# A change to a kernel

A Trainium2 kernel in raw Bass. Each change is traced through the code before it is run; then its result is given, and at the end why.

## The inputs

From the reference program:

~~~python
D_MODEL = 1024
BATCH = 1
SEQ = 256
DEPTH = 2
PLE_DIM = 256
N_HEADS = 16
HEAD_DIM = 64
ATT_DIM = N_HEADS * HEAD_DIM
NSA_KV_HEADS = 4
NSA_KV_DIM = NSA_KV_HEADS * HEAD_DIM
CMP_BLOCK = 32
CMP_STRIDE = 16
CMP_HIDDEN = 256
SEL_BLOCK = 64
SEL_TOPN = 16
WINDOW = 512
NSA_Q_BLOCK = 64
NSA_PROJ = ATT_DIM + 6 * NSA_KV_DIM + 3 * N_HEADS
MOBA_KV_HEADS = 4
MOBA_KV_DIM = MOBA_KV_HEADS * HEAD_DIM
MOBA_BLOCK = 256
MOBA_TOPK = 3
MOBA_Q_BLOCK = 16
N_GROUPS = 4
EXPERTS_PER_GROUP = 8
N_EXPERTS = N_GROUPS * EXPERTS_PER_GROUP
TOPK_IN_GROUP = 2
D_EXPERT = 128
NORM_EPS = 1e-6
FORCED_SCORE = 1e9
DEPTH_2 = 1
D_MIX = D_MODEL
D_POOL = D_MIX // 2
D_ATTN = D_MIX - D_POOL
POOL_WINDOWS = (2, 4, 8, 16)
N_POOL_GROUPS = len(POOL_WINDOWS)
POOL_GROUP_DIM = D_POOL // N_POOL_GROUPS
N_HEADS_2 = D_ATTN // HEAD_DIM
DILATION_PAIRS = ((128, 1), (512, 4), (2048, 16))
Q_BLOCK = 128
D_PROJ_IN = D_POOL + 3 * D_ATTN
D_FF = 2816
N_MOD = 9
EPS = 1e-6
_drawn_inputs = setup_inputs
def setup_inputs(seed=0):
    out = dict(first_inputs(seed))
    for name, value in second_inputs(seed + 1).items():
        if name != "x":
            out[name + "_2"] = value
    return out
def setup_inputs(seed=0):
    import zlib
    import numpy as np
    out = dict(_drawn_inputs(seed))
    spreads = {}
    factors = {'ln_ple': 2.721,
     'a_ck_pos': 4.009,
     'k_norm_shared': 3.111,
     'b_q_norm': 2.934,
     'moe_b_expert': 3.181,
     'b_ada_2': 4.014,
     'g_ffn1_2': 8.0,
     'g_mix_2': 6.733,
     'pool_scale_2': 8.0,
     'g_ffn2_2': 8.0}
    for name, (base, spread) in spreads.items():
        noise = np.random.default_rng([zlib.crc32(name.encode()), seed]).standard_normal(out[name].shape)
        drawn = base * np.exp(spread * noise) if base else spread * noise
        out[name] = jnp.asarray(drawn.astype(out[name].dtype))
    for name, factor in factors.items():
        out[name] = (out[name] * factor).astype(out[name].dtype)
    return out
~~~

## The kernel

This version passes the check below. Parts that the changes do not touch are left out, as marked.

~~~python
import collections
import math
from contextlib import ExitStack
import numpy as np
import concourse.bass as bass
from concourse import mybir
ALU = mybir.AluOpType
ACT = mybir.ActivationFunctionType
F32 = mybir.dt.float32
F32R = mybir.dt.float32r
AX = mybir.AxisListType.X
P = 128
D = 1024
TT = 2
CH = 2048
RING = 6
NSEM = 8
WBUF = 3
AHEAD = 2
EPS = 1e-6
BIG = 1e30
FAR = -2.0 ** 100
# ... lines 23 to 25 left out
    at = 0
# ... lines 27 to 34 left out
NCOL = col_layout()
# ... lines 36 to 39 left out
    def up(self, name, *labels, by=1):
        self.count[name] += by
        for label in labels:
            self.value[label] = (self.handles[name], self.count[name])
        return self.handles[name]
    def restart(self):
        self.count, self.dry = {n: 0 for n in self.handles}, False
    def at(self, *label):
        if self.dry:
            return self.value.get(label, (self.handles["full"], 1))
        return self.value[label]
# ... lines 51 to 79 left out
def plan_stream(w):
# ... lines 81 to 137 left out
    chunks, loads, first = [], [], {}
# ... lines 139 to 150 left out
def program(nc, d, out, plan, first_chunk):
    with ExitStack() as ctx:
        def sb(name, shape, dt=F32):
            return ctx.enter_context(nc.sbuf_tensor(name, shape, dt))
        def ap(t, at, n, parts=P):
            return t[0:parts, at:at + n]
        ring = sb("ring", [P, RING, CH])
        wh = sb("wh", [P, WBUF, CH], F32R)
        wl = sb("wl", [P, WBUF, CH], F32R)
        H = sb("H", [P, TT, D])
        XN = sb("XN", [P, TT, D])
# ... lines 162 to 167 left out
        AR = sb("AR", [P, 11008])
# ... lines 169 to 172 left out
        KR = sb("KR", [P, 288], F32R)
        S = sb("S", [P, 640])
        iota = sb("iota", [P, 8])
        C = sb("C", [P, NCOL])
# ... lines 177 to 182 left out
        VBK = AR[:, 8960:9984].rearrange("p (a n) -> p a n", a=2)
        ND = AR[:, 10240:10496]
        routers = [n for n, (kind, width, *_) in enumerate(plan) if kind == "raw" and width == 288]
        split_no, splits_before, ada_no = {}, [], []
        for n, (kind, *_) in enumerate(plan):
            splits_before.append(len(split_no))
            if kind == "split":
                split_no[n] = len(split_no)
# ... lines 191 to 197 stand in the diff
        place = {}
        def ps(*key):
            return PS[place.get(key, 0)]
        def col(name, i=0, n=1):
            return C[:, COLS[name][0] + i:COLS[name][0] + i + n]
# ... lines 203 to 210 left out
        def two(v):
            return v.rearrange("p (a n) -> p a n", a=2)
        XNF = XN[:, :, :].rearrange("p a n -> p (a n)")
# ... lines 214 to 217 left out
        KV = two(ap(AR, 5888, 3072))
# ... lines 219 to 221 left out
        KK = [XNF[:, 1024 * i:1024 * i + 1024].rearrange("p (g n) -> p g n", g=4) for i in range(2)]
# ... lines 223 to 255 left out
        nsa_pairs = [[(h, KV[:, :, 768 + 512 * i + 64 * (h // 4):832 + 512 * i + 64 * (h // 4)]) for h in (2 * j, 2 * j + 1)] for j in range(8) for i in range(2)]
# ... lines 257 to 259 left out
        HID = ap(AR, 512, 1024).rearrange("p (j a n) -> p j a n", j=2, a=2)
# ... lines 261 to 274 left out
        MT = S[:, 584:632]
# ... lines 276 to 288 left out
        for name, n in (("L", 36), ("mg", 1), ("sg", 1), ("gx", 4), ("og", 4), ("g_eq", 4), ("g_t", 4), ("g_m", 1), ("sel", 32), ("x", 8),
# ... lines 290 to 292 left out
            v = two(R[:, at_:at_ + 2 * n])
            RV[name], at_ = v[:, :, 0] if n == 1 else v, at_ + 2 * n
        OFF = R[:, 1000:1004].rearrange("p (a n) -> p a n", a=2)
        RK = R[:, 1004:1016]
# ... lines 297 to 303 stand in the diff
                ada_due[stage, j] = [q // 4 for q in ada_quarters(stage, j - 1) if q % 4 == 3] if j else []
        POOLED = {"ffn1": (1,), "o2": (1,), "ffn2": ()}
        SHIFTED, WHOLE = ("ffn1", "mix2", "ffn2"), ("mix0", "nsa", "moba", "mixer")
        def h_labels(stage):
            return [("h", stage, t, hf) for t in range(TT) for hf in range(2)]
        def tensor_program(e):
            freed_by, turn_, held, chunk = {}, collections.Counter(), set(), [0]
# ... lines 311 to 328 left out
            def weights(halved=False):
                k = split_no[next_chunk()]
                e.wait_ge(*(at("wlo half", k) if halved else at("wlo", k)))
# ... lines 332 to 473 left out
            def attention(name, pairs, k, jo, ready, hooks={}, closing=None, behind={}, stage=None):
# ... lines 475 to 835 left out
            def moe(l, stage):
# ... lines 837 to 843 stand in the diff
                    for t in range(TT):
                        e.wait_ge(*at("kv", 0, t))
                    for u in range(2):
                        for t in range(TT):
                            v = KV[:, t, 256 * i + 128 * u:256 * i + 128 * u + 128]
                            ins = e.transpose(b[:, 256 * u + 128 * t:256 * u + 128 * t + 128], v, ID)
                    ins.then_inc(up("full", ("blk", i)))
                def first_layer(i, of=tuple(range(8))):
                    chunks = [raw(), raw()]
                    b = bank("fl", i, by=[("gelu", i)], of=of)
                    e.wait_ge(*at("bl", i))
                    for k in range(16):
                        r, c = chunks[k // 8][1].rearrange("p (t n) -> p t n", t=8), 64 * (k % 2)
                        ins = e.matmul(b[c:c + 64, 0:256], BL[i][:, k, :], r[:, k % 8, :], start=k < 2, stop=k >= 14, skip_group_check=True)
                    ins.then_inc(up("full", ("fl halves", i), *[("raw", c) for c, _ in chunks]))
                def turn_first_layer(i):
                    b = ps("fl", i)
                    e.wait_ge(*at("fl copy", i))
                    for j in range(2):
# ... lines 863 to 868 stand in the diff
                blocks(1)
# ... lines 870 to 874 left out
                w2 = two(col("w2k", 0, 128))
# ... lines 876 to 885 left out
                def second_layer():
# ... lines 887 to 893 left out
                    ins.then_inc(up("full", ("vc",)))
# ... lines 895 to 904 left out
                def compressed_and_values():
# ... lines 906 to 909 left out
                def turn_compressed(hf):
                    b = bank("pct", hf, by=[("pct", hf)], of=(0, 1, 2, 3))
                    e.wait_ge(*at("pc", hf))
                    for t in range(TT):
                        ins = e.transpose(b[0:120, tok(t)], CS[:, t, 8 * hf:8 * hf + 8, :].rearrange("p h n -> p (h n)"), ID)
                    ins.then_inc(up("full", ("pct_full", hf)))
                def closing(j, o):
                    e.wait_ge(*at("pct", j // 4))
                    e.wait_ge(*at("vb", 1))
                    return e.matmul(o[:, 0:256], VBK[0:120, j // 4, tok(j % 4)], PCT[:, 256 * (j // 4):256 * (j // 4) + 256],
                                    start=False, stop=True, skip_group_check=True)
                def keys(part, i):
                    g = 4 * (i % 2) + i // 4
                    return KS[part][:, g:g + 1, :].broadcast_to([P, 2, 256])
                def ready(i):
                    k = [("lo", ("kt", a), 0) for a in range(2)] if i == 0 else []
                    return k + ([("lo", ("qt", i // 8), i % 8)] if i % (4 if i >= 8 else 4) == 0 else [])
# ... lines 927 to 933 stand in the diff
                key_rows(1, 0)
# ... lines 935 to 939 left out
                def keys(part, i):
                    return KS[part][:, i // 2:i // 2 + 1, :].broadcast_to([P, 2, 256])
# ... lines 942 to 944 left out
                def late_heads(*js, of=(6,)):
                    turn_heads(("bt", 1), QN[:, :, 512:1024], js, [("bn", 1)], of)
                attention("moba", moba_pairs, keys, 0, ready,
                          {1: lambda: late_heads(0, 1, 2, 3, of=(6, 7)), 2: lambda: late_heads(4, 5), 3: lambda: late_heads(6, 7, of=(0, 1, 2, 3))}, stage="o1")
            def mixer(stage):
# ... lines 950 to 966 left out
                e.wait_ge(*at("ag"))
# ... lines 968 to 1001 left out
        class Ahead:
# ... lines 1003 to 1005 left out
            def due(self, ahead):
                n, out = self.taken, []
                self.taken += 1
                while self.next < len(self.order) and self.next <= n + ahead:
                    c = self.order[self.next]
                    if c in split_no:
                        if split_no[c] - WBUF >= splits_before[self.order[n]]:
                            break
                        out.append(c)
                    self.next += 1
                return out
# ... lines 1017 to 1019 left out
        def scalar_program(e):
            chunks = Ahead()
# ... lines 1022 to 1028 left out
            def take(times=1, ahead=AHEAD):
                for _ in range(times):
                    split(chunks.due(ahead))
            def split_half(n, x, b):
                k = split_no[n]
                h, r = (v.rearrange("p (b x n) -> p b x n", b=b, x=2)[:, :, x, :] for v in (wh[:, k % WBUF, :], ring[:, n % RING, :]))
                if x == 0:
                    e.wait_ge(*at("land", n))
                    if k >= WBUF:
                        e.wait_ge(*at("used", k - WBUF))
                e.activation(h, r, ACT.Copy, scale=1.0).then_inc(up("whi", ("whi", k) if x else ("whi half", k)))
# ... lines 1040 to 1116 left out
            def attention(name, pairs, jo, hooks={}, splits=()):
                n = len(pairs)
                for i in range(n + 3):
                    if i < n:
                        mn, sm, _ = stat(i)
                        if i >= 3:
                            e.wait_ge(*at("tu", name, i - 3, 1))
                        for t in (1, 0):
                            o, w = p_of(i, t), 256 if t else 128
                            src = two(ps("s", name, i, t)[:, 0:2 * w])
                            e.wait_ge(*at("mn", name, i, t))
                            for u in range(2):
                                ins = e.activation(o[:, u, :], src[:, u, :], ACT.Exp, scale=1.0, bias=mn[:, t, u:u + 1], accum_out=sm[:, t, u:u + 1])
                            ins.then_inc(up("act", ("ex", name, i, t)))
                    if i in hooks:
                        hooks[i]()
                    if 2 <= i < n + 2:
                        m = i - 2
                        for u in range(2):
                            if m >= 2:
                                e.wait_ge(*at("va", name, m - 2, u))
                            e.wait_ge(*at("tu", name, m, u))
                            e.activation(PT[2 * (m % 2) + u], ps("tu", name, m, u)[:, 0:384], ACT.Copy, scale=1.0).then_inc(up("act", ("pt", name, m, u)))
                    if i >= 3:
                        if (i - 2) % BRANCHES[name] == 0:
                            j = pairs[i - 3][0][0] // 2
# ... lines 1143 to 1152 stand in the diff
                        for hf in range(2):
                            e.wait_ge(*at("adasum", part, hf))
                            e.activation(GTB[:, part // 3 % 2, half(hf)], ps("ada", part, hf)[:, :], ACT.Copy,
                                         scale=1.0 if part == 5 else 0.5).then_inc(up("act", ("gate", part, hf)))
            def gated(name, n, l):
# ... lines 1158 to 1163 left out
                def turn_hidden(j):
# ... lines 1165 to 1167 left out
                    e.activation(HT[:, j % 2, 0, :], ps("tn", name, j)[:, :], ACT.Copy, scale=1.0).then_inc(up("act", ("hth", name, j)))
# ... lines 1169 to 1182 left out
            def moe(l, stage):
# ... lines 1184 to 1186 left out
                name, gain = f"moe{l}", col(f"ffn{l}", 0, 8)
# ... lines 1188 to 1206 left out
            def experts(l):
                name = f"moe{l}"
                gain = col(f"ffn{l}", 0, 8)
# ... lines 1210 to 1297 left out
            def nsa():
# ... lines 1299 to 1310 left out
                split(chunks.one())
                e.wait_ge(*at("rs", "mix0"))
                for t in range(TT):
                    e.wait_ge(*at("pj", "kv0", t))
                    e.activation(KV[:, t, half(0)], ps("pj", "kv0", t)[:, :], ACT.Copy, scale=rs(t)).then_inc(up("act", ("kv", 0, t)))
                e.wait_ge(*at("rows", "mix0"))
# ... lines 1317 to 1322 stand in the diff
                    for t in range(TT):
                        b = ps("pj", f"kv{c}", t)
                        e.wait_ge(*at("pj", f"kv{c}", t))
                        e.activation(KV[:, t, half(c)], b[:, :], ACT.Copy, scale=rs(t)).then_inc(up("act", ("kv", c, t)))
                        e.activation(SQ[:, t, 256 * c - 256:256 * c], b[:, 0:256], ACT.Square, scale=rs(t)).then_inc(up("act", ("kvsq", c, t)))
                def q_part(c):
                    for t in range(TT):
                        b = ps("pj", f"q{c}", t)
                        e.wait_ge(*at("pj", f"q{c}", t))
                        e.activation(QN[:, t, half(c)], b[:, :], ACT.Copy, scale=rs(t)).then_inc(up("act", ("q", c, t)))
# ... lines 1333 to 1340 stand in the diff
                    e.wait_ge(*at("fl halves", i))
                    e.activation(FL, ps("fl", i)[:, 0:256], ACT.Copy, scale=1.0).then_inc(up("act", ("fl copy", i)))
# ... lines 1343 to 1345 left out
                for i in range(2):
                    high(("kt", i), range(4), lambda j, n: KS[0][:, 4 * i + j:4 * i + 4:2, :], col(f"ak{i + 1}"), True)
                e.wait_ge(*at("fl", 0))
                e.activation(HTS[0], two(ps("fl", 0)[:, 256:384])[:, :, 0:60], ACT.Gelu_apprx_tanh, scale=1.0).then_inc(up("act", ("gelu", 0)))
# ... lines 1350 to 1352 left out
                e.activation(kc, ps("kc")[0:60, 0:64], ACT.Copy, scale=1.0).then_inc(up("act", ("kcraw",)))
                e.activation(VBK[0:60, 0, 64:128], ps("kc")[0:60, 0:64], ACT.Square, scale=1.0, accum_out=s60).then_inc(up("act", ("kcsq",)))
# ... lines 1355 to 1368 left out
                def late_heads(*js):
                    high(("qt", 1), js, lambda j, n: every_other(8 + j, n), S[:, 8:9])
                def weigh_and_bend():
                    weigh(0)
# ... lines 1373 to 1379 stand in the diff
                    e.wait_ge(*at("xs", "kv", t, 7))
                    for i in range(8):
                        e.activation(XF[:, i, tok(t)], ps("fm", "kv", t, i // 4)[:, tok(i % 4)], ACT.Copy,
                                     scale=col("mix1", i)).then_inc(up("xraw", ("xf", "mix1", t, i)))
# ... lines 1384 to 1386 left out
                high_rows("kv", 1, col("kv", 0, 8))
# ... lines 1388 to 1393 left out
                for t in range(TT):
                    e.wait_ge(*at("pj", "skv", t))
                    e.activation(KV[:, t, 0:512], ps("pj", "skv", t)[:, :], ACT.Copy, scale=rs(t)).then_inc(up("act", ("skv", t)))
                    e.activation(SQ[:, t, 0:256], ps("pj", "skv", t)[:, 0:256], ACT.Square, scale=rs(t)).then_inc(up("act", ("skvsq", t)))
                root(S[:, 160:168], "skvss", 1).then_inc(up("act", ("skvroot",)))
                for c in range(2):
                    if c == 0:
                        take(2)
                    for t in range(TT):
# ... lines 1403 to 1406 left out
                        e.activation(QN[:, t, half(c)], b[:, :], ACT.Copy, scale=rs(t)).then_inc(up("act", ("bq", c, t)))
# ... lines 1408 to 1415 left out
                def late_heads(*js):
                    high(("bt", 1), js, lambda j, n: every_other(8 + j, n), S[:, 8:9])
                attention("moba", moba_pairs, 0, {1: lambda: late_heads(0, 1, 2, 3), 2: lambda: late_heads(4, 5), 3: lambda: late_heads(6, 7)}, (4, 6))
            def mixer(stage):
                begin("mix2", stage, MT[:, 24:32], MT[:, 16:24], [("mod", 3), ("mod", 4)])
                end("mix2", stage, MT[:, 24:32], MT[:, 16:24])
                def z_part(c):
# ... lines 1423 to 1426 left out
                    for t in range(TT):
                        e.wait_ge(*at("pj", ("z", c), t))
                        e.activation(Z[:, t, half(c)], ps("pj", ("z", c), t)[:, :], ACT.Copy, scale=0.125 if c == 1 else 1.0).then_inc(up("act", ("z", c, t)))
                def pool_mean(g):
# ... lines 1431 to 1433 left out
                    e.activation(pooled(g), ps("pm", g)[:, 0:256], ACT.Copy, scale=1.0).then_inc(up("act", ("pm", g)))
                def pool_mix(g):
                    e.wait_ge(*at("px_full", g))
                    e.activation(pooled(g), ps("px", g)[:, 0:256], ACT.Copy, scale=col("pool", g)).then_inc(up("act", ("px", g)))
# ... lines 1438 to 1450 left out
                high("zk", range(8), lambda j, n: KS[0][:, j:j + 2 * n - 1:2, :], 1.0, True)
# ... lines 1452 to 1461 stand in the diff
            ple(0, "moe0")
# ... lines 1463 to 1474 left out
            for t in range(TT):
                squares("end", t, lambda hf: ("h", "ffn2", t, hf))
# ... lines 1477 to 1482 stand in the diff
                    h = wh[:, k % WBUF, :]
                    e.wait_ge(*at("whi", k))
                    e.tensor_tensor(wl[:, k % WBUF, :], ring[:, n % RING, :], h.bitcast(F32), ALU.subtract).then_inc(up("wlo", ("wlo", k)))
# ... lines 1486 to 1491 stand in the diff
                for x in range(2):
                    c = slice(1024 * x, 1024 * x + 1024)
                    ins = e.tensor_tensor(wl[:, k % WBUF, c], ring[:, n % RING, c], wh[:, k % WBUF, c].bitcast(F32), ALU.subtract)
                    if x == 0:
                        between()
                ins.then_inc(up("wlo", ("wlo", k)))
# ... lines 1498 to 1519 left out
            def low_all(name, gain, groups):
                for i in groups:
                    e.wait_ge(*at("xh", name, i | 1))
                    e.scalar_tensor_tensor(out=XL[:, i, :], in0=ps("fm", name, i // 2)[:, 256 * (i % 2):256 * (i % 2) + 256], scalar=gain[:, i:i + 1],
                                           in1=XH[:, i, :].bitcast(F32), op0=ALU.mult, op1=ALU.subtract).then_inc(up("xsplit", ("xs", name, i)))
            def router_low(name, n, c):
                e.wait_ge(*at("rwh", name))
                e.tensor_tensor(router(n, 1), ring[:, c % RING, 0:8 * n].rearrange("p (t n) -> p t n", t=8), router(n, 0).bitcast(F32), ALU.subtract).then_inc(up("dve", ("rwl", name), ("raw", c)))
            def rows(name, t, groups, free=()):
                for label in free:
                    e.wait_ge(*at(*label))
                for i in groups[::2]:
# ... lines 1532 to 1535 left out
                    e.tensor_tensor(lo, x, h.bitcast(F32), ALU.subtract).then_inc(up("xsplit", ("xs", name, t, i), ("xs", name, t, i + 1)))
            def low_rows(name, t, gain, groups=range(8)):
                for i in groups:
                    if i % 4 == 0:
# ... lines 1540 to 1549 stand in the diff
            def shifted(name):
                n, b = chunks.one()[0], 1 if name == "mix2" else 2
                split_half(n, 0, b)
                rows(name, 0, range(4, 8))
                mean(name, 1)
                split_half(n, 1, b)
                inverse_root(name, 1)
                rows(name, 1, range(8))
            def add_to_h(stage, t, hf, b, ready, gate=None, parts=()):
                dst, tmp = H[:, t, half(hf)], XN[:, t, half(hf)]
                e.wait_ge(*at(*ready))
                if gate is None:
                    e.tensor_tensor(dst, b[:, :], dst, ALU.add).then_inc(up("hnew", ("h", stage, t, hf), ("hps", stage, t, hf)))
# ... lines 1563 to 1566 left out
                if t not in POOLED[stage]:
                    e.wait_ge(*at("hps", stage, t, hf))
                    e.tensor_tensor(dst, dst, tmp, ALU.add).then_inc(up("hnew", ("h", stage, t, hf)))
            def low_part(l, t, hf):
                e.wait_ge(*at("hh", l, t, hf))
                c = slice(4 * hf, 4 * hf + 4)
                e.tensor_tensor(HL[:, t, c, :], by_group(t, hf), HH[:, t, c, :].bitcast(F32), ALU.subtract).then_inc(up("dve", ("hl", l, t, hf)))
# ... lines 1574 to 1626 left out
            def attention(name, pairs, jo, gated=False, hooks={}, splits=(), behind_first=None):
                n = len(pairs)
                late = []
                def weights_of(m):
                    _, sm, fa = stat(m)
                    e.wait_ge(*at("ex", name, m, 0))
                    e.reciprocal(fa, sm).then_inc(up("dve", ("fa", name, m)))
                    e.wait_ge(*at("fa", name, m))
                    if gated:
                        g = 6 * (m // 2) + 1 + m % 2
                        e.tensor_tensor(fa, fa, GT[:, :, g:g + 4:3], ALU.mult).then_inc(up("dve", ("fg", name, m)))
                        e.wait_ge(*at("fg", name, m))
                    for t in (1, 0):
                        v = p_of(m, t)
                        ins = e.tensor_tensor(v, v, fa[:, t, :].unsqueeze(2).broadcast_to([P, 2, 256 if t else 128]), ALU.mult)
                    ins.then_inc(up("dve", ("p", name, m)))
                def rest(j):
                    e.wait_ge(*at("xh", name, j))
                    e.tensor_tensor(XL[:, jo + j, :], ps("o", name, j)[:, 0:256], XH[:, jo + j, :].bitcast(F32),
                                    ALU.subtract).then_inc(up("xsplit", ("xs", name, jo + j)))
                for i in range(n + 3):
                    if i == 1 and behind_first:
                        weights_of(0)
                        behind_first()
                    if i < n:
                        mn = stat(i)[0]
                        for t in (1, 0):
                            w = 256 if t else 128
                            e.wait_ge(*at("s", name, i, t))
                            e.tensor_reduce(mn[:, t, :], two(ps("s", name, i, t)[:, 0:2 * w]), AX, ALU.max, negate=True).then_inc(up("dve", ("mn", name, i, t)))
                    if 1 <= i <= n and not (i == 1 and behind_first):
                        weights_of(i - 1)
# ... lines 1659 to 1668 stand in the diff
                        late.append(pairs[i - 3][0][0] // 2)
                rest(late.pop())
            def ada_turned(part):
                c = 2 * (part // 3) + part % 3
                dst = MT[:, 8 * c:8 * c + 8]
                for hf in range(2):
                    e.wait_ge(*at("adasum", part, hf))
                    e.tensor_reduce(dst[:, 4 * hf:4 * hf + 4], ps("ada", part, hf)[:, :].rearrange("p (a n) -> p a n", a=4), AX,
                                    ALU.add).then_inc(up("dve", ("turnsum", part, hf)))
                e.wait_ge(*at("turnsum", part, 1))
                e.tensor_tensor(dst, dst, col("ab", 8 * c, 8), ALU.add).then_inc(up("dve", ("mod", part)))
# ... lines 1680 to 1802 left out
            def gated(name, n, l):
                def hidden(j):
                    for t in range(TT):
                        b, dst = ps("gu", name, j, t), HID[:, j % 2, t, :]
# ... lines 1807 to 1839 left out
            def experts(l):
                name, gain = f"moe{l}", col(f"ffn{l}", 0, 8)
# ... lines 1842 to 1905 left out
            def ple(l):
                name = f"ple{l}"
                gain, first_half, second_half = col(name, 0, 8), range(4), range(4, 8)
                def gate_rows(t, hf):
                    tmp, dst = XN[:, t, half(hf)], H[:, t, half(hf)]
# ... lines 1911 to 1944 left out
            def nsa():
# ... lines 1946 to 1954 left out
                split(chunks.one())
                def kv_part(c):
                    take(2)
                    ada_pieces(4)
                    for t in range(TT):
                        if c:
# ... lines 1961 to 1972 stand in the diff
                        base = KK[i][:, g, :]
                        src = bass.AP(base.tensor, base.offset, [list(base.ap[0]), [2, 16], [16, 15]])
                        ins = e.tensor_tensor(BL[i][:, :, 15 * g:15 * g + 15], src, pos.unsqueeze(2).broadcast_to([P, 16, 15]), ALU.add)
                    ins.then_inc(up("dve", ("bl", i)))
                def q_part(c):
# ... lines 1978 to 1983 stand in the diff
                kv_part(1)
                blocks(0)
                blocks(1)
# ... lines 1987 to 1992 left out
                e.tensor_scalar(S[:, 8:9], col("aq"), 0.125, None, ALU.mult).then_inc(up("dve", ("g8", "aq")))
# ... lines 1994 to 2018 left out
                def compressed_keys():
                    e.wait_ge(*at("kct"))
                    kv = ps("kct")[0:64, 0:60].rearrange("p (g n) -> p g n", g=4)
                    for r in (0, 64):
                        ins = e.tensor_scalar(KB[r:r + 64, :, 0, :], kv, col("ak0")[0:64, :], None, ALU.mult)
                    e.wait_ge(*at(*then(ins, "kbh")))
                    for r in (0, 64):
# ... lines 2026 to 2037 stand in the diff
                    n = slice(8 * hf, 8 * hf + 8)
# ... lines 2039 to 2064 left out
                def turn_compressed(hf):
                    e.wait_ge(*at("pct_full", hf))
                    e.tensor_copy(PCT[:, 256 * hf:256 * hf + 256], ps("pct", hf)[0:120, 0:256]).then_inc(up("dve", ("pct", hf)))
                def first_hook():
                    q_norm("qn", "qroot", 1)
                    e.wait_ge(*at("ct"))
# ... lines 2071 to 2084 stand in the diff
                low_rows("kv", 1, col("kv", 0, 8))
                rows("mix1", 0, range(8), [("pj", "skv", 0)])
# ... lines 2087 to 2096 left out
                e.tensor_scalar(S[:, 8:9], col("bq"), 0.125, None, ALU.mult).then_inc(up("dve", ("g8", "bq")))
# ... lines 2098 to 2107 left out
                def late_heads(*js):
                    low(("bt", 1), js, lambda j, n: every_other(8 + j, n), lambda j, n: every_other(8 + j, n), S[:, 8:9])
# ... lines 2110 to 2112 left out
            def mixer():
                shifted("mix2")
                def pool_split(g):
# ... lines 2116 to 2118 left out
                    e.tensor_tensor(XL[:, g, :], pooled(g), XH[:, g, :].bitcast(F32), ALU.subtract).then_inc(up("xsplit", ("xs", "mixer", g)))
# ... lines 2120 to 2128 left out
                e.wait_ge(*at("lm"))
                e.tensor_copy(TH, ND[:, :]).then_inc(up("dve", ("th",)))
                e.wait_ge(*at("th"))
                e.tensor_tensor(TL, ND[:, :], TH.bitcast(F32), ALU.subtract).then_inc(up("dve", ("tl",)))
# ... lines 2133 to 2135 left out
                attention("mixer", mix_pairs, 4, False, {1: pool_second, 2: pool_third}, (1, 3))
            e.wait_ge(*at("diag"))
            e.tensor_copy(IDR[:, :], AR[:, 512:640]).then_inc(up("dve", ("ident",)))
# ... lines 2139 to 2147 stand in the diff
            moe(0)
            ple(0)
# ... lines 2150 to 2161 left out
            e.wait_ge(*at("gf"))
# ... lines 2163 to 2169 left out
        def gpsimd_program(e):
            def add_to_h(stage, hf):
                dst = H[:, 1, half(hf)]
                e.wait_ge(*at("hps", stage, 1, hf))
                e.tensor_tensor(dst, dst, XN[:, 1, half(hf)], ALU.add).then_inc(up("hpool", ("h", stage, 1, hf)))
# ... lines 2175 to 2177 left out
            def add_bias(part):
                e.wait_ge(*at("br", part))
                e.wait_ge(*at("piece", part, 15))
# ... lines 2181 to 2186 stand in the diff
            e.memset(ones[:, :], 1.0)
            e.memset(epsc[:, :], EPS).then_inc(up("pool", ("zeros",)))
            e.wait_ge(*at("zeros"))
            e.affine_select(out=AR[:, 512:640], in_=AR[:, 512:640], compare_op=ALU.not_equal, fill=1.0, base=0, pattern=[[-1, P]],
# ... lines 2191 to 2194 left out
            e.memset(AR[:, 0:128], 0.0).then_inc(up("pool", ("zeros2",)))
            e.wait_ge(*at("zeros2"))
            e.affine_select(out=AR[:, 0:128], in_=AR[:, 0:128], compare_op=ALU.is_ge, fill=FAR, base=0, pattern=[[-1, P]],
                            channel_multiplier=1).then_inc(up("pool", ("tri",)))
            e.dma_start(AR[:, 128:408], d["kr"]).then_inc(up("kr", ("kr",), by=16), 16)
# ... lines 2200 to 2206 stand in the diff
            e.dma_start(ND[:, :], d["lm"]).then_inc(up("lm", ("lm",), by=16), 16)
            e.dma_start(WP, d["w_pool_2"][0].rearrange("g c n -> c g n")).then_inc(up("wp", ("wp",), by=16), 16)
# ... lines 2209 to 2212 left out
            add_bias(5)
            for hf in range(2):
# ... lines 2215 to 2220 stand in the diff
            bias_row(8)
            e.dma_start(GF, d["g_final_2"].unsqueeze(0).broadcast_to([P, D])).then_inc(up("gf", ("gf",), by=16), 16)
            add_bias(8)
        def sync_program(e):
# ... lines 2225 to 2227 left out
            for n, (_, width, chunk, of_group) in enumerate(plan):
                if n >= RING:
                    if n - RING in split_no:
                        e.wait_ge(*at("wlo", split_no[n - RING]))
                    else:
                        e.wait_ge(*at("raw", n - RING))
# ... lines 2234 to 2237 left out
                        group[l] = e.value_load(GI[0:1, l:l + 1], min_val=first_chunk[l], max_val=first_chunk[l] + 36)
                    src = d["stream"][bass.ds(group[l] + (chunk - first_chunk[l]), 1), :, 0:width].rearrange("a p n -> p (a n)")
# ... lines 2240 to 2245 stand in the diff
                    e.dma_start(out[0, tok(t), half(hf)], XN[:, t, half(hf)]).then_inc(up(f"out{t}{hf}", ("out", t, hf), by=16), 16)
# ... lines 2247 to 2269 left out
def constants():
# ... lines 2271 to 2275 left out
    ct = np.where(dc[:, :, None, :] >= 0, -slopes.astype(np.float32)[None, None, :, None] * dc[:, :, None, :].astype(np.float32), -BIG)
    mult = (dist >= 0) * ((dist <= 128) * 1.0 + (dist % 4 == 0) + (dist % 16 == 0))
    lm = np.where(mult > 0, np.log(np.maximum(mult, 1)), FAR).astype(np.float32)[:, 128:384]
    kr = np.zeros((P, 280), np.float32)
    kr[0:3, 0:256] = np.arange(256) - 192
    left = np.concatenate([slopes, 2.0 ** -np.arange(1.0, 9)]).astype(np.float32)
    for i in range(3):
        kr[i, 256:280] = (left.view(np.uint32) & np.uint32(0xFFFF0000)).view(np.float32)
        left = left - kr[i, 256:280]
    ag = np.zeros((P, 4, 384), np.float32)
# ... lines 2286 to 2292 left out
    cmask = np.zeros((P, 8), np.float32)
    for r in range(120):
        cmask[r, r // 15] = 1.0
    before = np.triu(np.ones((P, P), np.float32), 1)
# ... lines 2297 to 2299 left out
def pack(inp, cst):
    def f8(v):
        return np.reshape(v, (P, 8))
    def blocks(v):
        return np.reshape(v, (8, P)).T
    def two(v):
        return np.tile(np.reshape(v, (64, 1)), (2, 1))
# ... lines 2307 to 2321 left out
def kernel(**inputs):
# ... lines 2323 to 2326 left out
    chunks, plan, first_chunk = plan_stream(inp)
# ... lines 2328 to 2345 left out
~~~

## The check

Each version is built for the chip and then run in the instruction-level simulator with its race detector on. The run must end, and the outputs must be finite and agree with the reference within bounds. A version can fail by a data race, a semaphore race, a deadlock, NaN or inf, wrong values, a read of memory that it has not written, or a refusal by the build. The simulator fills memory that was never written with NaN and refuses most reads of bytes that still belong to an earlier tile. The race detector takes semaphore waits and drains, with what follows from them, as order. Queue order serves between TensorE's matmuls and transposes, except in the row-tile case below; on another engine it does not order a compute instruction's write after an earlier compute instruction's read, whatever the distance. It also counts as data races, when nothing orders them, two engines on one PSUM bank and 32-partition quadrant, reads included; two matmuls from different row tiles of one tiling mode into one bank and quadrant; and two Pool instructions in which different Q7 cores both read or both write the same 16 partitions, the cores being counted from each operand's start partition. A wait on an engine's compute instruction covers its earlier compute instructions. Most reads of SBUF or PSUM bytes last written under another tensor's name are refused, padding included.

## Change 1, to the kernel above

~~~diff
--- before.py
+++ after.py
@@ -191,7 +191,7 @@
             elif kind == "ada":
                 ada_no.append(n)
         names = [f"w{i}" for i in range(NSEM)]
-        names += ["x0", "x1", "cols", "kr", "ct", "pl", "br", "lm", "wp", "ag", "gf", "out00", "out01", "out10", "out11"]
+        names += ["x0", "x1", "gain", "cols", "kr", "ct", "pl", "br", "lm", "wp", "ag", "gf", "out00", "out01", "out10", "out11"]
         names += ["full", "whi", "wlo", "xraw", "act", "xsplit", "dve", "hnew", "hpool", "pool"]
         G = Signals({n: ctx.enter_context(nc.semaphore("s_" + n)) for n in names})
         up, at = G.up, G.at
@@ -297,7 +297,7 @@
         GS = R[:, 1016:1017]
         CWS = R[:, 1024:1147].rearrange("p (a n) -> p a n", a=3)
         REUSED = {1: 0, 4: 2, 5: 3, 6: 4, 8: 5}
-        halves = set()
+        halves, left = set(), []
         ada_due, part_order = {}, [p for stage in ADA for p in ADA[stage]]
         for stage in ("ffn1", "ffn2"):
             for j in range(12):
@@ -837,7 +837,6 @@
                 experts(l, stage)
             def nsa():
                 turn_rows("mix0", range(4), [("x", 0), ("x", 1)])
-                e.wait_ge(*at("cols"))
                 narrow_split("mix0", 48)
                 def blocks(i):
                     b = bank("blk", i, by=[("kk", i)])
@@ -863,6 +862,7 @@
                         ins = e.matmul(b[:, 256 + 64 * j:320 + 64 * j], FL[:, tok(j)], ID2[:, :], start=True, stop=True)
                     ins.then_inc(up("full", ("fl", i)))
                 project("kv0", "mix0", lambda t: [("kv", 0, t)], halved=True)
+                e.wait_ge(*at("cols"))
                 narrow_rows("mix0", 48, [("gt", 1)])
                 project("kv1", "mix0", lambda t: [("kvsq", 1, t)])
                 blocks(0)
@@ -927,7 +927,7 @@
                 def late_heads(*js):
                     turn_heads(("qt", 1), QN[:, :, 512:1024], js, [("qn", 1)], (6,))
                 attention("nsa", nsa_pairs, keys, 0, ready,
-                          {0: compressed_and_values, 2: second_layer, 3: lambda: late_heads(4, 5, 6, 7),
+                          {0: compressed_and_values, 2: second_layer, 4: lambda: late_heads(4, 5, 6, 7),
                            6: lambda: compressed(1)}, closing,
                           {3: lambda: turn_compressed(0), 8: lambda: turn_compressed(1)}, "o0")
             def moba():
@@ -1143,10 +1143,7 @@
                             e.wait_ge(*at("o", name, j))
                             e.activation(XH[:, jo + j, :], ps("o", name, j)[:, 0:256], ACT.Copy, scale=1.0).then_inc(up("xraw", ("xh", name, j)))
                     if i in splits:
-                        part = chunks.due(AHEAD)[0]
-                        split_half(part, 0, 1)
-                    if i - 1 in splits:
-                        split_half(part, 1, 1)
+                        take()
             def ada_sums(stage, j):
                 for part in ada_due[stage, j]:
                     if part % 3 == 2:
@@ -1317,6 +1314,7 @@
                 gv = ps("rows", "mix0")[:, 0:96].rearrange("p (a n) -> p a n", a=2)
                 for t in range(TT):
                     e.activation(GT[:, t, :], gv[:, t, :], ACT.Sigmoid, scale=rs(t)).then_inc(up("act", ("gt", t)))
+                e.wait_ge(*at("cols"))
                 e.activation(SC8, col("c", 0, 8), ACT.Silu, scale=1.0).then_inc(up("act", ("silu_c",)))
                 def kv_part(c):
                     take(2)
@@ -1333,8 +1331,17 @@
                         if c:
                             e.wait_ge(*at("qss", 0, t))
                         e.activation(SQ[:, t, :], b[:, :], ACT.Square, scale=rs(t)).then_inc(up("act", ("qsq", c, t)))
+                def blocks(i):
+                    pv = two(ps("blk", i)[:, :])
+                    e.wait_ge(*at("blk", i))
+                    for u in range(2):
+                        e.activation(KK[i][0:64, u:4:2, :], pv[64 * u:64 * u + 64, :, :], ACT.Copy, scale=1.0)
+                        ins = e.activation(KK[i][64:128, u:4:2, 0:255], pv[64 * u:64 * u + 64, :, 1:256], ACT.Copy, scale=1.0)
+                    ins.then_inc(up("act", ("kk", i)))
                 take(2)
                 kv_part(1)
+                blocks(0)
+                blocks(1)
                 kv_part(2)
                 root(S[:, 160:176], "kvss", 2, 1).then_inc(up("act", ("kvroot",)))
                 def first_layer(i):
@@ -1373,7 +1380,7 @@
                     first_layer(1)
                     e.wait_ge(*at("cubic"))
                     e.activation(HTS[0], HTS[0], ACT.Tanh, scale=math.sqrt(2.0 / math.pi)).then_inc(up("act", ("tanh",)))
-                attention("nsa", nsa_pairs, 0, {0: weigh_and_bend, 1: lambda: late_heads(0, 1, 2, 3), 3: lambda: late_heads(4, 5, 6, 7),
+                attention("nsa", nsa_pairs, 0, {0: weigh_and_bend, 1: lambda: late_heads(0, 1, 2, 3), 4: lambda: late_heads(4, 5, 6, 7),
                                                 6: lambda: weigh(1)}, (8, 11))
             def moba(stage):
                 def query_rows(t):
@@ -1452,10 +1459,10 @@
                 high("zq", range(8), every_other, 1.0)
                 z_part(3)
                 attention("mixer", mix_pairs, 4, {0: pool_first, 1: pool_second, 2: pool_third}, (1, 3))
-            e.dma_start(C[:, :], d["cols"]).then_inc(up("cols", ("cols",), by=16), 16)
+            e.dma_start(C[:, 0:8], d["cols"][:, 0:8]).then_inc(up("gain", ("gain",), by=16), 16)
             e.wait_ge(*at("ident"))
             warm("mix0")
-            e.wait_ge(*at("cols"))
+            e.wait_ge(*at("gain"))
             nsa()
             take(4)
             moe(0, "o0")
@@ -1477,6 +1484,7 @@
                 root_of("end", t)
         def vector_program(e):
             chunks, pieces = Ahead(), {"n": 0}
+            del left[:]
             def split(ns):
                 for n in ns:
                     k = split_no[n]
@@ -1486,6 +1494,8 @@
             def take(times=1, ahead=AHEAD):
                 for _ in range(times):
                     split(chunks.due(ahead))
+            def leave():
+                left.extend(chunks.due(AHEAD))
             def split_around(n, between):
                 k = split_no[n]
                 e.wait_ge(*at("whi", k))
@@ -1540,10 +1550,10 @@
                         e.wait_ge(*at("xh", name, t, i + 3))
                     e.scalar_tensor_tensor(out=XL[:, i, tok(t)], in0=ps("fm", name, t, i // 4)[:, tok(i % 4)], scalar=gain[:, i:i + 1],
                                            in1=XH[:, i, tok(t)].bitcast(F32), op0=ALU.mult, op1=ALU.subtract).then_inc(up("xsplit", ("xs", name, t, i)))
-            def split_half(n, x, b, by_halves=True):
+            def split_half(n, x, b):
                 k = split_no[n]
                 h, lo, r = (v.rearrange("p (b x n) -> p b x n", b=b, x=2)[:, :, x, :] for v in (wh[:, k % WBUF, :], wl[:, k % WBUF, :], ring[:, n % RING, :]))
-                if x == 0 and by_halves:
+                if x == 0:
                     halves.add(k)
                 e.wait_ge(*at("whi", k) if x else at("whi half", k))
                 e.tensor_tensor(lo, r, h.bitcast(F32), ALU.subtract).then_inc(up("wlo", ("wlo", k) if x else ("wlo half", k)))
@@ -1659,10 +1669,7 @@
                     if i in hooks:
                         hooks[i]()
                     if i - 1 in splits:
-                        part = chunks.due(AHEAD)[0]
-                        split_half(part, 0, 1, False)
-                    if i - 2 in splits:
-                        split_half(part, 1, 1, False)
+                        leave()
                     if late:
                         rest(late.pop())
                     if i >= 3 and (i - 2) % BRANCHES[name] == 0:
@@ -1961,12 +1968,6 @@
                             e.wait_ge(*at("kvsq", c, t))
                             e.tensor_reduce(ss[:, t, 4 * c - 4:4 * c], heads(SQ[:, t, 256 * c - 256:256 * c]), AX, ALU.add).then_inc(up("dve", ("kvss", c, t)))
                 def blocks(i):
-                    pv = two(ps("blk", i)[:, :])
-                    e.wait_ge(*at("blk", i))
-                    for u in range(2):
-                        e.tensor_copy(KK[i][0:64, u:4:2, :], pv[64 * u:64 * u + 64, :, :])
-                        ins = e.tensor_copy(KK[i][64:128, u:4:2, 0:255], pv[64 * u:64 * u + 64, :, 1:256])
-                    ins.then_inc(up("dve", ("kk", i)))
                     pos = col("posk" if i == 0 else "posv", 0, 16)
                     e.wait_ge(*at("kk", i))
                     for g in range(4):
@@ -1978,6 +1979,9 @@
                     for t in range(TT):
                         e.wait_ge(*at("qsq", c, t))
                         e.tensor_reduce(qss[:, t, 8 * c:8 * c + 8], heads(SQ[:, t, :]), AX, ALU.add).then_inc(up("dve", ("qss", c, t)))
+                e.wait_ge(*at("kr"))
+                e.tensor_copy(KR[:, 0:280], AR[:, 128:408]).then_inc(up("dve", ("fixed",)))
+                e.wait_ge(*at("cols"))
                 for i in range(2):
                     e.memset(BL[i][:, :, 60:64], 0.0)
                 kv_part(0)
@@ -2026,12 +2030,6 @@
                         ins = e.scalar_tensor_tensor(out=KB[r:r + 64, :, 1, :], in0=kv, scalar=col("ak0")[0:64, :], in1=KB[0:64, :, 0, :].bitcast(F32),
                                                      op0=ALU.mult, op1=ALU.subtract)
                     ins.then_inc(up("dve", ("kb",)))
-                def compressed_values():
-                    e.wait_ge(*at("vc"))
-                    for hf in range(2):
-                        dst = VBK[0:120, hf, :].rearrange("p (a n) -> p a n", a=8)
-                        e.tensor_tensor(dst, ps("vc")[0:120, 64 * hf:64 * hf + 64].unsqueeze(1).broadcast_to([120, 8, 64]),
-                                        col("cmask", 0, 8)[0:120, :].unsqueeze(2).broadcast_to([120, 8, 64]), ALU.mult).then_inc(up("dve", ("vb", hf)))
                 def late_heads(*js):
                     low(("qt", 1), js, lambda j, n: every_other(8 + j, n), lambda j, n: every_other(8 + j, n), S[:, 8:9])
                 def parts(hf):
@@ -2071,14 +2069,13 @@
                     compressed(0)
                 def third_hook():
                     late_heads(0, 1, 2, 3)
-                    compressed_values()
                     normalise(0)
                 def fifth_hook():
                     late_heads(4, 5, 6, 7)
                 compressed_keys()
                 q_part(1)
                 attention("nsa", nsa_pairs, 0, True,
-                          {0: first_hook, 2: third_hook, 3: lambda: turn_compressed(0), 4: fifth_hook,
+                          {0: first_hook, 2: third_hook, 3: lambda: turn_compressed(0), 5: fifth_hook,
                            6: lambda: compressed(1), 7: lambda: normalise(1), 8: lambda: turn_compressed(1)}, (8, 11), gelu)
             def moba():
                 take()
@@ -2139,9 +2136,7 @@
             e.tensor_tensor(ID2[:, :], AR[:, 512:576], AR[:, 576:640], ALU.add).then_inc(up("dve", ("ident2",)))
             e.wait_ge(*at("tri"))
             e.tensor_copy(MK[:, :], AR[:, 0:128])
-            e.wait_ge(*at("kr"))
-            e.tensor_copy(KR[:, 0:280], AR[:, 128:408]).then_inc(up("dve", ("fixed",)))
-            e.wait_ge(*at("cols"))
+            e.wait_ge(*at("gain"))
             e.wait_ge(*at("iota"))
             nsa()
             out_project("o0", sums=(0,), gathered=0)
@@ -2181,6 +2176,14 @@
                 e.tensor_tensor(ACC[part][0:1, :], ACC[part][0:1, :], BR, ALU.add).then_inc(up("pool", ("ada", part)))
             def bias_row(part):
                 e.dma_start(BR, d["b_ada_2"][:, 1024 * part:1024 * part + 1024]).then_inc(up("br", ("br", part), by=16), 16)
+            def low_parts(ns):
+                for n in ns:
+                    k = split_no[n]
+                    e.wait_ge(*at("whi", k))
+                    for i in range(4):
+                        c = slice(512 * i, 512 * i + 512)
+                        ins = e.tensor_tensor(wl[:, k % WBUF, c], ring[:, n % RING, c], wh[:, k % WBUF, c].bitcast(F32), ALU.subtract)
+                    ins.then_inc(up("pool", ("wlo", k)))
             def p_rows(l):
                 e.dma_start(PL, d["pT"][:, l].rearrange("p a n -> p (a n)")).then_inc(up("pl", ("pl", l), by=16), 16)
             e.memset(AR[:, 512:640], 0.0)
@@ -2200,7 +2203,13 @@
             e.wait_ge(*at("land", 3))
             e.wait_ge(*at("bl", 1))
             e.dma_start(XNF[:, 0:480], d["ct"]).then_inc(up("ct", ("ct",), by=16), 16)
+            e.wait_ge(*at("vc"))
+            for hf in range(2):
+                dst = VBK[0:120, hf, :].rearrange("p (a n) -> p a n", a=8)
+                e.tensor_tensor(dst, ps("vc")[0:120, 64 * hf:64 * hf + 64].unsqueeze(1).broadcast_to([120, 8, 64]),
+                                col("cmask", 0, 8)[0:120, :].unsqueeze(2).broadcast_to([120, 8, 64]), ALU.mult).then_inc(up("pool", ("vb", hf)))
             for l in range(2):
+                low_parts(left[2 * l:2 * l + 2])
                 wait_h(f"o{l}")
                 p_rows(l)
             wait_h("ple1")
@@ -2215,6 +2224,7 @@
                 add_to_h("ffn1", hf)
             e.wait_ge(*at("fm", "mix2", 1, 1))
             e.dma_start(XNF[:, 0:1536], d["ag"]).then_inc(up("ag", ("ag",), by=16), 16)
+            low_parts(left[4:6])
             for hf in range(2):
                 add_to_h("o2", hf)
             wait_h("o2")
@@ -2240,6 +2250,8 @@
                 else:
                     src = d["stream"][chunk, :, 0:width]
                 e.dma_start(ring[:, n % RING, 0:width], src).then_inc(up(f"w{n % NSEM}", ("land", n), by=16), 16)
+                if n == 2:
+                    e.dma_start(C[:, 8:NCOL], d["cols"][:, 8:NCOL]).then_inc(up("cols", ("cols",), by=16), 16)
             for t in range(TT):
                 for hf in range(2):
                     e.wait_ge(*at("final", t, hf))
~~~

### Trace

1. The hunks, in order.
- Names: adds the semaphore `"gain"`.
- `left` is a new list beside `halves`.
- Tensor `nsa`: the wait on `cols` moves from before `narrow_split("mix0", 48)` to before `narrow_rows`.
- Tensor `nsa` attention: the `late_heads(4..7)` hook moves from 3 to 4.
- Scalar `attention`: the two `split_half` calls become one `take()`.
- Scalar `nsa`: waits on `cols` before `Silu` over `col("c")`.
- Scalar `blocks(i)`: now writes `KK[i]` from bank `blk`, signalling on `act`.
- Scalar hook 3 becomes 4.
- Scalar start: loads only `C[:, 0:8]` on `gain` and waits for that.
- Vector: `del left[:]`, `leave()`, `split_half` without `by_halves`, attention calls `leave()`.
- Vector `blocks`: the copies out of PSUM go, the adds into `BL` stay.
- Vector: `kr`/`fixed` and the `cols` wait move into `nsa`.
- Vector: `compressed_values` is deleted and its call removed from `third_hook`; hook 4 becomes 5.
- Vector start: waits on `gain`.
- Pool: `low_parts` writes `wl`, signalling on `pool`.
- Pool: the product from `ps("vc")` into `VBK` is issued after the `ct` load; `low_parts` is called with `left[2*l:2*l+2]` and `left[4:6]`.
- Sync: loads `C[:, 8:NCOL]` on `cols` when n == 2.

2. `gain` and `cols`. Can a read meet columns that have not landed? The DMA `C[:, 0:8]` increments `gain` by 16, and `e.wait_ge(*at("gain"))` is in the scalar and the vector stream. Each name has one DMA, so neither count can be filled by another transfer. The two column ranges 0:8 and 8:NCOL are disjoint and cover `C`. Whether columns 0:8 are the `mix0` gain is decided in `col_layout`, whose lines are left out. Scalar reads `col("c", 0, 8)` behind its new wait. Vector reads `posk` and `posv` in `blocks`, which follows `e.wait_ge(*at("cols"))` placed before `kv_part(0)`. Vector reads of `ak0`, `aq` and the rest come later still. The sync DMA at n == 2 waits for no ring slot, because n < RING = 6. No cycle is visible, and this closes on those waits.

3. `fixed`. The copy `e.tensor_copy(KR[:, 0:280], AR[:, 128:408])` sits later, but still behind `e.wait_ge(*at("kr"))`, and it keeps label `("fixed",)`. The Pool issues the `kr` DMA before it waits on `("land", 3)` and `("bl", 1)`. So the vector stream does not wait for a DMA that is itself behind vector work. Whether `AR[:, 128:408]` is overwritten in between depends on left-out lines; the printed views start at 512, 5888 and 8960, which do not touch it.

4. `blocks` on ScalarE. Operands: `pv[64*u:64*u+64]` in PSUM, start partitions 0 and 64, into SBUF partitions 0 or 64. ScalarE may read PSUM. Column counts: 256 to 256, and `1:256` to `0:255`, 255 each. For i = 0 and u = 0, group slots 0 and 2 are written on both partition halves; for u = 1, slots 1 and 3. `KK[i]` is 1024 wide, split as 4 by 256, so the indices fit. The final instruction increments `act` for `("kk", i)`, which covers the earlier three. The vector waits `at("kk", i)` before its adds, and the tensor `bank(... by=[("kk", i)])` follows the label. The scalar stream calls `blocks(0)` after `kv_part(1)`. The tensor stream projects `kv1` and then turns the blocks, which needs `("kv", 0, t)`, already issued by scalar. No wait points backwards here.

5. Does column 255 of the upper half of `KK` matter? The add reads `[[2, 16], [16, 15]]` from the base: the largest offset is 30 + 224 = 254. Column 255 is never read, so this closes.

6. Hooks 3 to 4 for the late heads. Tensor and scalar both use 4 for `late_heads(4..7)`, and vector uses 5 (`fifth_hook`), one trip behind as 4 was behind 3. `ready(i)` asks for `("qt", 1)` only from i = 8. Scalar iteration 4 and vector iteration 5 precede the scores of pair 8 and wait only on transposes issued at tensor hook 4. It closes.

7. `left`. Vector `leave()` runs at i - 1 in `splits`: nsa (8, 11) gives i = 9 and 12, moba (4, 6) gives 5 and 7, mixer (1, 3) gives 2 and 4. That is six calls; if each `due` yields one chunk, as the old `due(AHEAD)[0]` needed at least one, slices 0:2, 2:4 and 4:6 use them all. `del left[:]` clears the list at each trace of the vector program, so a second pass does not double it. The order in which the programs are traced is in left-out lines.

8. `low_parts`. `wl`, `ring` and `wh` are SBUF tensors, and the four column pieces of 512 make 2048 = CH. Pool waits for `("whi", k)`, and scalar's `take()` produces it with a full split. The slot's previous use is covered by the scalar's wait `used` on k - WBUF where that line is printed for `split_half`; the full `split` is partly left out. `("wlo", k)` now counts on semaphore `pool`, while `at` returns handle and count together, so the waiters on tensor and sync follow it. These operands are legal for Pool.

9. The moved product. Lines issued with the gpsimd engine:
`e.wait_ge(*at("vc"))`
`e.tensor_tensor(dst, ps("vc")[0:120, 64 * hf:64 * hf + 64].unsqueeze(1).broadcast_to([120, 8, 64]), ...)`.
Which memory is `ps("vc")`? `ps` is `return PS[place.get(key, 0)]`, a lookup of matmul output banks, and label `("vc",)` is signalled by the tensor engine's `ins.then_inc(up("full", ("vc",)))` in `second_layer`. TensorE writes only PSUM, so `ps("vc")` is a PSUM bank; whatever index `place` gives, the operand stays in `PS`. The destination `VBK` and `col("cmask")` are in SBUF.

10. Is that operand allowed? The Trainium skill's PSUM page states that GpSimd cannot touch PSUM, neither read nor write, and that any GpSimd operation with a PSUM operand fails the back end's verifier. The deleted form ran in `vector_program`, where a PSUM input is legal. In the new form no SBUF copy of `vc` stands between the bank and the Pool instruction. The wait on `vc` orders the access but does not give the engine a port.

11. Does this instruction get built on every path? It is straight-line code in `gpsimd_program`, outside any condition, `hf` = 0 and 1. Both instances carry the PSUM input.

12. Were it allowed, would the order hold? `vb` would be met after `vc`; `closing` waits on `("vb", 1)`. Pool is past the `ct` DMA, which waits on `("bl", 1)` only. No deadlock shows.

13. Weighing. The signals, the column split, the `KK` copies, the hook shift and the hand-over of low parts show no fault in the printed lines. The Pool `tensor_tensor` reading bank `vc` breaks an engine rule with certainty, before any simulated step. The forecast is a refusal at build time.

Verdict before the run: the build refuses it (chance of passing: 2 in 100).

### Result

The version was refused by the build.

~~~text
ValueError: I-798 (InstTensorTensor): ins[0], tensor 'ps7', is in PSUM, which the Pool engine (nc.gpsimd) cannot read or write, and the compiler refuses it. Issue this instruction on nc.vector or nc.scalar, or give it a tensor in SBUF
  line 2355, in kernel: program(nc, d, out, plan, first_chunk)
  line 2270, in program: @block.gpsimd
  line 2272, in _: gpsimd_program(e)
  line 2209, in gpsimd_program: e.tensor_tensor(dst, ps("vc")[0:120, 64 * hf:64 * hf + 64].unsqueeze(1).broadcast_to([120, 8, 64]),
~~~

## Trying a fix

Steps 9 and 10 found this fault. Tensor 'ps7' is the bank that `ps("vc")` resolves to, `ins[0]` of I-798 is that operand, and line 2209 is the moved product. The product needs an engine with a PSUM port; VectorE had one.

~~~diff
--- before.py
+++ after.py
@@ -2031,4 +2031,10 @@
                                                      op0=ALU.mult, op1=ALU.subtract)
                     ins.then_inc(up("dve", ("kb",)))
+                def compressed_values():
+                    e.wait_ge(*at("vc"))
+                    for hf in range(2):
+                        dst = VBK[0:120, hf, :].rearrange("p (a n) -> p a n", a=8)
+                        e.tensor_tensor(dst, ps("vc")[0:120, 64 * hf:64 * hf + 64].unsqueeze(1).broadcast_to([120, 8, 64]),
+                                        col("cmask", 0, 8)[0:120, :].unsqueeze(2).broadcast_to([120, 8, 64]), ALU.mult).then_inc(up("dve", ("vb", hf)))
                 def late_heads(*js):
                     low(("qt", 1), js, lambda j, n: every_other(8 + j, n), lambda j, n: every_other(8 + j, n), S[:, 8:9])
@@ -2070,4 +2076,5 @@
                 def third_hook():
                     late_heads(0, 1, 2, 3)
+                    compressed_values()
                     normalise(0)
                 def fifth_hook():
@@ -2204,9 +2211,4 @@
             e.wait_ge(*at("bl", 1))
             e.dma_start(XNF[:, 0:480], d["ct"]).then_inc(up("ct", ("ct",), by=16), 16)
-            e.wait_ge(*at("vc"))
-            for hf in range(2):
-                dst = VBK[0:120, hf, :].rearrange("p (a n) -> p a n", a=8)
-                e.tensor_tensor(dst, ps("vc")[0:120, 64 * hf:64 * hf + 64].unsqueeze(1).broadcast_to([120, 8, 64]),
-                                col("cmask", 0, 8)[0:120, :].unsqueeze(2).broadcast_to([120, 8, 64]), ALU.mult).then_inc(up("pool", ("vb", hf)))
             for l in range(2):
                 low_parts(left[2 * l:2 * l + 2])
~~~

VectorE may read one PSUM input, and the restored call stands where the passing kernel had it, between `late_heads(0, 1, 2, 3)` and `normalise(0)`. `("vb", hf)` counts on `dve` again, so `closing` waits on the right handle. `low_parts` uses only SBUF. The remaining risk is what the refusal hid: the later `KR` copy, the split `C` load, `KK` written by ScalarE and the list `left`, all resting partly on left-out lines. A pass is likelier than not. Chance of passing: 77 in 100.

The patched version failed with a data race.

~~~text
RaceCondition: Single-core race (core 0)
WRITE(AR) without proper synchronization with prior op READ(AR) which is DVE instruction #20, but this WRITE is only synchronized with DVE instructions through #17.
Prior Instruction I-3073 : DVE TensorCopy wait:S[s_kr]>=16 out=[dt.float32r@KR_set:[[288, 128], [1, 280]]] in=[dt.float32@AR_set+128:[[11008, 128], [1, 280]]]  update:S[s_dve]++1
Current Instruction I-3075 : DVE Memset wait:S[s_cols]>=16 out=[dt.float32@AR_set+60:[[11008, 128], [64, 16], [1, 4]]] mode=Const constant=0 
~~~

### A second try, on top of the first

The first fault is gone: the version now builds. A second fault, which the refusal hid, shows. The copy into `KR` (I-3073, DVE #20) reads `AR` columns 128 to 407. The memset of `BL[i][:, :, 60:64]` (I-3075) writes `AR` columns 60 + 64k to 63 + 64k, k from 0 to 15; for k = 2 to 5 these are 188 to 383, inside the read range. VectorE's queue does not order this write after that read, and the stream is synchronised only through #17; the `cols` wait covers a DMA. The change set this off by moving the copy right before the memsets. Step 3 missed the overlap. A wait on the copy's own label `("fixed",)` is needed before the memsets; it also covers earlier VectorE reads, such as `MK`'s.

~~~diff
--- before.py
+++ after.py
@@ -1982,4 +1982,5 @@
                 e.wait_ge(*at("kr"))
                 e.tensor_copy(KR[:, 0:280], AR[:, 128:408]).then_inc(up("dve", ("fixed",)))
+                e.wait_ge(*at("fixed"))
                 e.wait_ge(*at("cols"))
                 for i in range(2):
~~~

The wait follows the increment it counts in the same stream, so it cannot deadlock, and no count changes. Both memsets and every later write into `BL` then come after the copy's read. What remains is a third fault: another engine's write to `AR` columns 128 to 407, the `KK` copies on ScalarE, or the Pool's `low_parts`. The printed waits cover the last two; the first likely follows later VectorE signals. Chance of passing: 80 in 100.

The patched version passed the check.

The run confirms the patched version as a whole, though not on a chip: both faults are cured, and `compressed_values` returns to VectorE, so that part of the change is given up. The message places only `BL[0]` in `AR`; no run shows whether `BL[1]` needs the wait. "The printed waits cover the last two" goes too far: `low_parts` also rests on left-out lines of `split`. What else writes `AR` was a guess.

## Why change 1 failed

GpSimd can neither read nor write PSUM, by the Trainium skill's PSUM page, and no wait alters that. Before the change the product ran on `nc.vector`, which may take one tensor input from PSUM; its other input, `cmask`, is in SBUF.

The second fault has its own rule: in this check, queue order on VectorE does not put a write after an earlier read. The write needs a wait on that read or on a later compute instruction of the engine, a drain, or a wait from which one of these follows.

On a chip. The build refuses this version, so no program exists and nothing reaches a chip.

The trace in hindsight. The forecast was right. Steps 9 and 10 decided it, and step 11 rightly found no condition around the instruction. Step 12 is false in "waits on `("bl", 1)` only": `e.wait_ge(*at("land", 3))` also stands before the `ct` load. Step 3 is false in "the printed views start at 512, 5888 and 8960": `ND` starts at 10240, and `AR[:, 0:128]` is printed too; neither touches 128:408. It asked whether those columns are overwritten in between, but not whether a write right after the moved copy waits for its read. The memset of `BL` does not, as the first try's run showed, and step 13 does not list the moved copy among the parts it weighs. Step 6 is false in "wait only on transposes issued at tensor hook 4": in the printed loops scalar iteration 4 also waits on `("mn", name, i, t)` and vector iteration 5 on `("s", name, i, t)`. Steps 2, 3, 7 and 8 lean on left-out lines; the patched version keeps `gain`, the `KK` copies, the hook shifts and `low_parts`, and passes.

To carry over. When work moves to `nc.gpsimd`, follow every operand's helper, such as `ps(...)`, to its memory before studying the waits; a PSUM input or output on Pool is refused however well it is ordered. When a read moves later, look for the writes that now follow it with no wait or drain between that covers the read; the `cols` wait stood between here and did not.
